# A change to a kernel

A Trainium2 kernel in raw Bass. Each change is traced through the code before it is run; then its result is given, and at the end why.

## The inputs

From the reference program:

~~~python
D_MODEL = 1024
BATCH = 1
SEQ = 1024
DEPTH = 2
CONV_WIDTH = D_MODEL // 2
CONV_HEADS = 8
CONV_K = 3
POOL_WIDTH = D_MODEL // 2
POOL_WINDOWS = (2, 4, 8, 16)
POOL_GROUPS = len(POOL_WINDOWS)
POOL_GROUP_DIM = POOL_WIDTH // POOL_GROUPS
MIX_WIDTH = CONV_WIDTH + POOL_WIDTH
IN_COLS = 4 * CONV_WIDTH + 2 * POOL_WIDTH
NORM_EPS = 1e-6
DEPTH_2 = 1
CHUNK = 64
Q_BLOCK = 128
GMLP_BLOCK = 128
A_GROUPS = 4
A_GDIM = 64
A_WIDTH = A_GROUPS * A_GDIM
B_HEADS = 4
B_QK_DIM = 64
B_V_DIM = 2 * B_QK_DIM
B_WIDTH = B_HEADS * B_V_DIM
C_HEADS = 4
C_HEAD_DIM = 64
C_WIDTH = C_HEADS * C_HEAD_DIM
IDX_HEADS = 8
IDX_DIM = 32
TOPK_MAX = 256
MIX_WIDTH_2 = A_WIDTH + B_WIDTH + C_WIDTH
FFN_HIDDEN = -(-8 * D_MODEL // (3 * 256)) * 256
OFF_A_U = 0
OFF_A_V = OFF_A_U + A_WIDTH
OFF_B_Q = OFF_A_V + A_WIDTH
OFF_B_K = OFF_B_Q + B_HEADS * 2 * B_QK_DIM
OFF_B_V = OFF_B_K + B_HEADS * 2 * B_QK_DIM
OFF_C_Q = OFF_B_V + B_WIDTH
OFF_C_K = OFF_C_Q + C_WIDTH
OFF_C_V = OFF_C_K + C_WIDTH
def setup_inputs(seed=0):
    out = dict(first_inputs(seed))
    for name, value in second_inputs(seed + 1).items():
        if name != "x":
            out[name + "_2"] = value
    return out
def setup_inputs(seed=0):
    import zlib
    import numpy as np
    out = dict(_drawn_inputs(seed))
    spreads = {}
    factors = {'gmlp_b_s_2': 3.404,
     'gmlp_ln_g_2': 7.49,
     'gmlp_ln_b_2': 37.571,
     'lam_q1_2': 4.993,
     'lam_k1_2': 3.666,
     'lam_k2_2': 3.278,
     'diff_subln_g_2': 5.303,
     'ln1_b_2': 2.675,
     'ln2_b_2': 2.84}
    for name, (base, spread) in spreads.items():
        noise = np.random.default_rng([zlib.crc32(name.encode()), seed]).standard_normal(out[name].shape)
        drawn = base * np.exp(spread * noise) if base else spread * noise
        out[name] = jnp.asarray(drawn.astype(out[name].dtype))
    for name, factor in factors.items():
        out[name] = (out[name] * factor).astype(out[name].dtype)
    return out
~~~

## The kernel

This version passes the check below. Parts that the changes do not touch are left out, as marked.

~~~python
import math
from contextlib import ExitStack, contextmanager
import concourse.bass as bass
from concourse import mybir
FP32 = mybir.dt.float32
FP32R = mybir.dt.float32r
INT32 = mybir.dt.int32
BF16 = mybir.dt.bfloat16
ALU = mybir.AluOpType
ACT = mybir.ActivationFunctionType
AX = mybir.AxisListType
P = 128
D = 1024
T = 1024
KT = D // P
TT = T // P
HALF = 512
LAYERS = 2
CW = D // 2
# ... lines 20 to 24 left out
P1_ROLES = 6
SPLIT = 4
P1_LOOP = 2 * P1_ROLES
P1_UNITS = P1_ROLES * CB + P1_ROLES
# ... lines 29 to 47 left out
FFN = -(-8 * D // (3 * 256)) * 256
# ... lines 49 to 110 left out
class Again:
    def __init__(self, sem, base):
        self.sem, self.base = sem, base
    def at(self, n):
        return self.sem, self.base + n
# ... lines 116 to 129 left out
def loop(eng, count, tally=None, per=0):
    start = tally.n if tally else 0
    with eng.Fori(0, count) as i:
# ... lines 133 to 135 left out
    if tally:
        assert tally.n - start == per, (tally.n - start, per)
        tally.n, tally.off = start + per * count, 0
def build(nc, x, c, w_ada, b_ada, g_pre, w_in, w_conv, w_pool, pool_scale, w_out, g_post,
# ... lines 140 to 150 left out
    w_ada_v = w_ada.rearrange("l (p t) n -> l p t n", t=KT)
    with ExitStack() as ctx:
# ... lines 153 to 303 left out
        bank = [ctx.enter_context(nc.psum_tensor(f"pair{i}", [P, T], FP32)) for i in range(4)]
# ... lines 305 to 309 left out
        x_tile = [sem(f"x_tile{t}") for t in range(TT)]
        scale_loaded = [sem(f"scale_loaded{t}") for t in range(KT)]
        shift_loaded = x_tile
# ... lines 313 to 329 left out
        late_used, late_col, late_taken = sem("late_used"), sem("late_col"), sem("late_taken")
# ... lines 331 to 348 left out
        UL = P1_UNITS + 2 * KT
# ... lines 350 to 389 left out
            Again(row_summed, 2 + 2 * LP), Again(row_copied, 2 + 2 * LP), Again(ada_col, 3 + 2 * LP), Again(iq_copied, 2))
        f_kept, f_loaded = Again(x_kept, 32), [Again(s_, 48) for s_ in vw_loaded]
        bits_done, cand_ready, signs_done = sem("bits_done"), sem("cand_ready"), sem("signs_done")
        sign_cols = slice(len(COUNT_TILES), N_TS)
        cT_done, c_hi, c_lo, obT_done, ob_normed = (sem(n) for n in (
            "cT_done", "c_hi", "c_lo", "obT_done", "ob_normed"))
        cT_bank = bank[3][:, HALF + CH * CD:T].rearrange("p (b t) -> p b t", b=2)
        def o_nat(i):
            if i < TT // 2:
                return av_nat[:, 2 * i:2 * i + 2, :]
            return proj[:, S_BQ + i - TT // 2, 0:HALF].rearrange("p (a c) -> p a c", a=2)
        def keys(i):
            return P * (i + 1)
        def half(a):
            return slice(a * HALF, (a + 1) * HALF)
        def x_square(k):
            return (u_buf, conv, gate_buf, cu[:, TAPS - 1:])[k // 2][:, half(k % 2)]
        def tiles(a):
            return slice(a * TT // 2, (a + 1) * TT // 2)
        def staged(t):
            if t >= TT // 2:
                return act_region[:, 2 * FG + t - TT // 2, :]
            return tail[:, t, :] if t < 3 else silu_buf[:]
        def squared(t):
            o = (f_buf[:], rstd2_diag[:], w_raw[0][:].rearrange("p k c -> p (k c)"),
# ... lines 415 to 421 stand in the diff
            return o_ss[:, t, c_:c_ + 1]
        GATE, UP = U_GU % 2, (U_GU + 1) % 2
        def t_block(a, n):
            return a[:, 2 * n:2 * n + 2, :].rearrange("p a (h t) -> p (a h) t", h=2)
        T_HI = [t_block(f_hi, n) for n in range(3)] + [act_hi[:, 0:KB, half(1)]]
        T_LO = [t_block(f_lo, n) for n in range(3)] + [act_lo[:, 0:KB, half(1)]]
        T_RAW = [t_raw[:, KB * n:KB * (n + 1), :] for n in range(3)] + [act_region[:, KT:KT + KB, half(1)]]
        T4, T1, T2, T3 = range(4)
        def x1_block(a, k0, h):
            return a[:, k0:k0 + KB, half(h)]
        M_ACT = [(x1_block(act_hi, 0, 0), x1_block(act_lo, 0, 0)), (T_HI[T4], T_LO[T4]),
                 (x1_block(act_hi, KB, 0), x1_block(act_lo, KB, 0)), (T_HI[T1], T_LO[T1]), (T_HI[T2], T_LO[T2]),
                 (x1_block(act_hi, KB, 1), x1_block(act_lo, KB, 1)), (T_HI[T3], T_LO[T3])]
        M_T = (None, T4, None, T1, T2, None, T3)
        M_BANK = (0, 3, 0, 1, 2, 1, 2)
        M_MORE = (2, 5, 6)
        def m_weight(hi, i):
            if i < 3:
                return (early_hi if hi else early_lo)[:, i]
            slot, at = divmod(i - 3, 2)
            return (w_hi if hi else w_lo)[slot][:, KB * at:KB * (at + 1), :]
        def m_source(i):
            if i < 3:
                slot, at = ((GATE, 0), (UP, 1), (GATE, 1))[i]
                return w_raw[slot][:, KB * at:KB * (at + 1), :]
            return w_sum[:, i - 3]
        def quarter(p, b):
            return bank[2 * (p % 2) + b // 2][:, half(b % 2)]
        def p1_buf(p):
            return rstd2_diag[:, half(p % 2)]
        def down_weight(hi, a, n):
            if a < 2:
                return (early_hi if hi else early_lo)[:, a, 0:n]
            return (w_hi if hi else w_lo)[(U_DOWN + a) % 2][:, 0:n]
        def f_tile(hi, f):
            g = max(n for n in range(len(GROUPS)) if F_AT[n] <= f)
            k = f - F_AT[g]
            if g == 0:
                return (act_hi if hi else act_lo)[:, 2 * k:2 * k + 2, half(0)]
            a = ((f_hi, f_lo), (act_hi, act_lo))[1 - g % 2][0 if hi else 1]
            return a[:, k, :].rearrange("p (h t) -> p h t", h=2)
        def down_tiles(a):
            return GROUPS[a // KT]
        def u_blocks(l):
            return l * UL + P1_LOOP + 2
        def u_out(l):
# ... lines 468 to 484 stand in the diff
            if n == 4:
                return (spare_hi if hi else spare_los[g // BLOCKS])[:]
            return (w_hi if hi else w_lo)[n // 2][:, KB * (n % 2):KB * (n % 2 + 1), :]
        def b_total(g):
            n, at = SLOT_OF[g % BLOCKS], KB * (1 - g // BLOCKS)
            return wpool_sb[:, at:at + KB, :] if n == 4 else w_total[:, KB * n:KB * (n + 1), :]
        def b_raw(row, part):
            return w_raw[row][:, KB * part:KB * (part + 1), :]
        def b_source(i):
            return ((0, 0), (1, 1), (0, 1))[i]
        def b_free(eng, p, i):
            g = MS * p + i
            n = g % BLOCKS
            if SLOT_BEFORE[n] is not None:
                eng.wait_ge(*b_done.at(g - n + SLOT_BEFORE[n] + 1))
            elif SLOT_OF[n] < 4:
                eng.wait_ge(unit_done, 2 + u_blocks(p // LP) - 1 + SLOT_OF[n] // 2)
        def b_landed(eng, p, row):
            eng.wait_ge(raw_loaded[row], 16 * ((u_blocks(p // LP) + 2 * (p % LP)) // 2 + 1))
        def y_half(b, n):
            return b[:, half(n)]
        def d_halves(*units):
            return [u[:, half(n)] for u in units for n in range(2)]
        D_HI = {T4: d_halves(d_sq[:, 0], d_sq[:, 1]), T1: d_halves(d_sq[:, 2], d_y[:, 7]),
                T2: d_halves(d_y[:, 3], d_u[:]), T3: [act_hi[:, k, half(1)] for k in range(KB)]}
# ... lines 510 to 529 left out
        ADA_EARLY = 2
# ... lines 531 to 534 left out
        def _(sp):
            for t in range(TT):
                sp.dma_start(yT[:, t, :], x[0, t * P:(t + 1) * P, :]).then_inc(x_tile[t], 16)
            for t in range(KT):
                sp.dma_start(act_region[:, t, :], w_ada_v[0, :, t, D:2 * D]).then_inc(scale_loaded[t], 16)
            def load(u, slot, src):
                sp.wait_ge(hi_ready, 1 + u)
                sp.wait_ge(lo_ready, 1 + u)
                sp.dma_start(w_raw[slot][:], src).then_inc(raw_loaded[slot], 16)
            def load_in(l, u, slot, j, r):
                load(u, slot, w_in_v[l, :, :, bass.ds(ROLE_AT[r] + j * P, P)])
            def w_in_of(l, j, r):
                return w_in_v[l, :, :, ROLE_AT[r] + j * P:ROLE_AT[r] + (j + 1) * P]
            def blocks_used(p):
                sp.wait_ge(*b_summed.at(4 * p + 4))
                sp.wait_ge(*b_hi.at(MS * p + 3))
                sp.wait_ge(*b_lo.at(MS * p + 3))
            def load_blocks(p):
                for row, r in enumerate(PAIR_ROLES[kind_of(p)]):
                    l = p // LP
                    if p % LP:
                        blocks_used(p - 1)
                    else:
                        sp.wait_ge(hi_ready, 1 + u_blocks(l) + row)
                        sp.wait_ge(lo_ready, 1 + u_blocks(l) + row)
                    sp.dma_start(w_raw[row][:], w_in_of(l, turn_of(p) - CB * l, r)).then_inc(raw_loaded[row], 16)
# ... lines 561 to 579 stand in the diff
                    sp.wait_ge(*b_done.at(BLOCKS))
                    sp.dma_start(wpool_sb[:, CB:, :], w_pool[1].rearrange("g c d -> c g d")).then_inc(small_loaded, 16)
                load(l * UL + P1_UNITS + n, n % 2, w_out_v[l, :, :, n % KT * P:(n % KT + 1) * P])
            for l in range(LAYERS):
                for q in range(P1_LOOP):
                    if l == 0 and q == 1:
                        for t in range(KT):
                            sp.wait_ge(x_tile[t], 16)
                            sp.dma_start(act_region[:, KT + t, :], w_ada_v[0, :, t, 0:D]).then_inc(shift_loaded[t], 16)
                    if l == 0 and q == 2:
                        sp.dma_start(wpool_sb[:, 0:CB, :], w_pool[0].rearrange("g c d -> c g d")).then_inc(small_loaded, 16)
                    load_in(l, l * UL + q, q % 2, 0, HALF_ORDER[q // P1_ROLES][q % P1_ROLES])
                for row, r in enumerate(PAIR_ROLES[0]):
                    load(u_blocks(l) - 2 + row, row, w_in_of(l, 1, r))
                for p in range(LP * l, LP * (l + 1)):
                    load_blocks(p)
                for n in range(2 * KT):
                    load_out(l, n)
                    for m in LATE_LOAD[l].get(n, ()):
                        load_late(l, m)
                    if l == LAYERS - 1 and n in (KT + 2, KT + 3):
                        s_ = n - KT - 2
                        sp.wait_ge(late_col, 5)
                        sp.wait_ge(y_conv, 1 + CB * LAYERS)
                        sp.wait_ge(y_pool, 1 + CB * LAYERS)
# ... lines 605 to 711 left out
            for q in range(KT):
                if q >= 2:
                    load_down(N_DOWN + q)
                if q == 1:
                    sp.wait_ge(f_hi_done, FB)
                    sp.wait_ge(f_lo_done, FB)
                    sp.dma_start(g_row[:], ln2_g.broadcast_to([P, D])).then_inc(rows_loaded, 16)
                    sp.dma_start(b_row[:], ln2_b.broadcast_to([P, D])).then_inc(rows_loaded, 16)
# ... lines 720 to 733 left out
        def _(pool):
# ... lines 735 to 737 left out
            own.did(g.affine_select(out=identity[:], in_=identity[:], compare_op=ALU.not_equal, fill=1.0,
                                    base=0, pattern=[[-1, P]], channel_multiplier=1))
# ... lines 740 to 749 left out
            own.did(g.iota(iota_t[:], pattern=[[1, 16]], base=1, channel_multiplier=0,
# ... lines 751 to 753 left out
            own.did(g.iota(bit_no[:], pattern=[[-1, 32]], base=BITS - 1, channel_multiplier=0))
# ... lines 755 to 761 left out
            for n in range(KT):
                s_, t = divmod(n, KT)
                l, third = divmod(ADA_EARLY + s_, 3)
                if n >= 2:
                    pool.wait_ge(late_used, n - 1)
                pool.dma_start(late_piece[n % 2][:], w_ada_v[l, :, t, third * D:(third + 1) * D])\
                    .then_inc(late_loaded[n % 2], 16)
            pool.wait_ge(late_used, KT)
# ... lines 770 to 813 left out
            g.iota(dist_bias[:], pattern=[[-1, T]], base=T - P, channel_multiplier=1,
# ... lines 815 to 844 left out
        def _(act):
# ... lines 846 to 866 left out
            for t in range(TT):
                act.wait_ge(x_tile[t], 16)
# ... lines 869 to 877 left out
            def hi_next(base, j, per, r):
                act.wait_ge(unit_done, 1 + base + per * j + r + 2)
                s_ = (base + r) % 2
                act.wait_ge(raw_loaded[s_], j * (8 * per) + 16 * ((base + r) // 2 + 2))
# ... lines 882 to 885 left out
            def in_hi(l, a, ks):
                for k in ks:
                    act.wait_ge(t_ready, (2 * l + a) * KT + k + 1)
                    A(act_hi[:, k, half(a)], yT[:, k, half(a)], ACT.Identity, bias=mod[:, l, k:k + 1]).then_inc(s_hi, 1)
# ... lines 890 to 910 left out
            def role(l, j, r, split=False):
                n = CB * l + j
                if r == 0:
                    act.wait_ge(c_used, 1 + n)
                    A(u_buf[:], bank[0][:], ACT.Copy).then_inc(u_copied, 1)
                if r == 3:
                    act.wait_ge(y_conv, 1 + n)
                    A(gate_buf[:], bank[3][:], ACT.Silu).then_inc(gate_done, 1)
                if r == 4:
                    act.wait_ge(mixed, 1 + n)
                    A(wpool_now, wpool_sb[:, bass.ds(CB * l + j, 1), :].rearrange("p a d -> p (a d)"),
                      ACT.Copy).then_inc(wpool_ready, 1)
                    act.wait_ge(pooled, 1 + n)
                    if split:
                        A(p_buf[:, PAD + HALF:], bank[0][:, half(1)], ACT.Copy).then_inc(p_copied, 1)
                    else:
                        A(p_buf[:, PAD:], bank[0][:], ACT.Copy).then_inc(p_copied, 1)
                if r == 5:
                    act.wait_ge(y_pool, 1 + n)
                    if split:
                        act.wait_ge(gp_half, 2 * l + 1)
                        A(gp_buf[:, half(0)], gp_buf[:, half(0)], ACT.Silu).then_inc(gp_half, 1)
                        A(gp_buf[:, half(1)], bank[1][:, half(1)], ACT.Silu).then_inc(gp_done, 1)
                    else:
                        A(gp_buf[:], bank[1][:], ACT.Silu).then_inc(gp_done, 1)
# ... lines 936 to 1018 left out
            def block_turns(l):
# ... lines 1020 to 1024 left out
                role(l, 1, 0)
# ... lines 1026 to 1073 left out
            in_hi(0, 0, range(KT))
            for l in range(LAYERS):
                base, out0 = l * UL, l * UL + P1_UNITS
                for q in range(P1_ROLES):
                    hi_at(base + q + 2)
# ... lines 1079 to 1082 left out
                    if l == 0 and q in (1, 2):
                        in_hi(0, 1, range(4 * (q - 1), 4 * q))
# ... lines 1085 to 1093 left out
                    if l and q == 3:
                        root(4, 1)
                    if l and q == 4:
                        in_hi(1, 1, range(3))
                    if l and q == 5:
                        in_hi(1, 1, range(3, KT))
                act.wait_ge(small_loaded, 16 * (l + 1))
                for q, r in enumerate(HALF_ORDER[1]):
                    hi_at(base + P1_ROLES + q + 2)
                    role(l, 0, r, split=True)
                block_turns(l)
                own.did(A(table[:], ones[:, 0:1], ACT.Sqrt))
                for d in range(KT):
                    hi_at(out0 + d + 2)
                    o_taken(l, 0, d)
                    if d < 2:
                        y_hi(l, 1, range(4 * d, 4 * d + 4))
                for d in range(KT):
                    hi_at(out0 + KT + d + 2)
                    o_taken(l, 1, d)
                    if d == 0:
                        root(1 if l == 0 else 5, 0)
                    if l == 0 and d in (1, 2):
                        x_squares(0, range(4 * (d - 1), 4 * d))
                    if l == 0 and d == 2:
# ... lines 1119 to 1126 stand in the diff
                        act.dma_start(x_mid[:, :, half(0)], xT[:, :, half(0)]).then_inc(x_kept, 16)
                    if l and d in (4, 5):
                        act.wait_ge(vw_loaded[d - 4], 16)
                        A(vw_hi[:, 4 * (d - 4):4 * (d - 3), :], vw_raw[:, 4 * (d - 4):4 * (d - 3), :], ACT.Copy)\
                            .then_inc(vw_hi_done, 1)
            def b_leave(t):
                if t == 0:
                    act.wait_ge(x_kept, 16)
                act.wait_ge(vc_done, t + 1)
                A(bv_nat[:, t, :], bank[0][:, half(t % 2)], ACT.Copy).then_inc(vc_copied, 1)
            b_leave(0)
            root(6, 1)
            b_leave(1)
            x_hi(1, range(4))
            b_leave(2)
            x_hi(1, range(4, KT))
            b_leave(3)
            def v_hi(g, s_):
                act.wait_ge(vw_loaded[s_], 48)
                act.wait_ge(vc_done, TT)
                A(vw_hi[:, 4 * s_:4 * s_ + 4, :], vw_raw[:, 4 * s_:4 * s_ + 4, :], ACT.Copy).then_inc(vw_hi_done, 1)
            hi_next(U_IDX, 0, 2, 0)
            A(index_tmp, bank[2][0:64, :], ACT.Copy).then_inc(ik_copied, 1)
            for g in range(4):
                A(proj[32 * g:32 * g + 32, S_IK, :], bank[2][0:32, :], ACT.Copy).then_inc(ik_copied, 1)
# ... lines 1152 to 1230 left out
            def exps(item):
                n = keys(item // ITEMS)
                last = pairs_of(item)[-1]
                for m in range(2):
                    act.wait_ge(ttr_done, 2 * last + m + 1)
# ... lines 1236 to 1471 left out
        def _(dve):
            v = nc.vector
            own = Tally(dve, dve_own)
            for s_ in (c_used, y_conv, pooled, y_pool, f_mul, late_taken):
# ... lines 1476 to 1487 left out
            own.did(v.tensor_scalar(rstd_col[:], rstd_col[:], 1.0 / D, RMS_EPS, ALU.mult, ALU.add))
            v.reciprocal(rstd_col[:], rstd_col[:]).then_inc(var_ready, 1)
            def rooted(chain, a):
                dve.wait_ge(stat_done, chain)
                r = rstd_col[:, tiles(a)]
                own.did(v.tensor_scalar(r, bank[3][:, a * HALF:a * HALF + TT // 2], 1.0 / D, RMS_EPS,
# ... lines 1494 to 1497 left out
            def ada_add(acc, piece, t, used, first=0):
                if t == first:
                    i = v.tensor_scalar(acc[:], piece, c_col[:, t:t + 1], None, ALU.mult)
                else:
                    i = v.scalar_tensor_tensor(acc[:], piece, c_col[:, t:t + 1], acc[:], ALU.mult, ALU.add)
                i.then_inc(used, 1)
            def scale_add(n):
                t = SCALE_SUMS[n]
                dve.wait_ge(scale_loaded[t], 16)
                ada_add(ada_sum, act_region[:, t, :], t, ada_used, SCALE_SUMS[0])
                dve.wait_ge(ada_used, n + 1)
            def shift_add(n):
                t = SHIFT_SUMS[n]
                dve.wait_ge(shift_loaded[t], 32)
                ada_add(shift_sum, act_region[:, KT + t, :], t, ada_used, SHIFT_SUMS[0])
# ... lines 1513 to 1526 left out
            dve.wait_ge(lam_loaded, 16 * 4)
            for m in range(2):
                own.did(v.tensor_tensor(lam_rows[:, 2 * m, :], lam_rows[:, 2 * m, :], lam_rows[:, 2 * m + 1, :],
                                        ALU.mult))
                own.did(v.tensor_reduce(lam[:, m:m + 1], lam_rows[:, 2 * m, :], AX.X, ALU.add))
            dve.sem_inc(par_ready, 1)
            own.did(v.reciprocal(win_fix[:], win_fix[:]))
            shift_add(0)
            mod_all = mod[:].rearrange("p l n -> p (l n)")
            dve.wait_ge(ada_col, 1)
            own.did(v.tensor_tensor(mod_all[:, KT:2 * KT], scale_cols, params[:, ROW_B_ADA + KT:ROW_B_ADA + 2 * KT],
                                    ALU.add))
            def pre(l):
                own.did(v.scalar_tensor_tensor(pre_gain[:, l], mod[:, l, KT:2 * KT], 1.0,
                                               params[:, ROW_G_PRE + l * KT:ROW_G_PRE + (l + 1) * KT],
                                               ALU.add, ALU.mult))
            def post(l):
                own.did(v.tensor_tensor(post_gain[:, l], mod[:, l, 2 * KT:3 * KT],
                                        params[:, ROW_G_POST + l * KT:ROW_G_POST + (l + 1) * KT], ALU.mult))
            pre(0)
            def late_pieces(j, ts):
                for t in ts:
                    dve.wait_ge(late_loaded[t % 2], j * (8 * KT) + 16 * (t // 2 + 1))
                    ada_add(late_sum, late_piece[t % 2][:], t, late_used)
                    dve.wait_ge(late_used, j * KT + t + 1)
# ... lines 1552 to 1558 stand in the diff
                at = (ADA_EARLY + s_) * KT
                v.tensor_tensor(mod_all[:, at:at + KT], late_columns[s_], params[:, ROW_B_ADA + at:ROW_B_ADA + at + KT],
                                ALU.add).then_inc(late_taken, 1)
                dve.wait_ge(late_taken, s_ + 2)
            def lo_at(u):
                dve.wait_ge(hi_ready, 1 + u + 2)
                v.tensor_tensor(w_lo[u % 2][:], w_raw[u % 2][:], f32(w_hi[u % 2][:]), ALU.subtract)\
                    .then_inc(lo_ready, 1)
            def lo_next(base, j, per, r):
                dve.wait_ge(hi_ready, 1 + base + per * j + r + 4)
                s_ = (base + r) % 2
                v.tensor_tensor(w_lo[s_][:], w_raw[s_][:], f32(w_hi[s_][:]), ALU.subtract)\
                    .then_inc(lo_ready, 1)
            def in_scale(l, a, ks):
                dve.wait_ge(rstd_spread, 1 + a if l == 0 else (4, 6)[a])
                for k in ks:
                    v.scalar_tensor_tensor(yT[:, k, half(a)], xT[:, k, half(a)], pre_gain[:, l, k:k + 1],
                                           bank[2][:, half(a)], ALU.mult, ALU.mult).then_inc(t_ready, 1)
            def in_lo(l, a, ks):
                for k in ks:
                    dve.wait_ge(s_hi, (4 * l + a) * KT + k + 1)
                    v.scalar_tensor_tensor(act_lo[:, k, half(a)], yT[:, k, half(a)], mod[:, l, k:k + 1],
                                           f32(act_hi[:, k, half(a)]), ALU.add, ALU.subtract).then_inc(s_lo, 1)
            def y_lo(l, a, ks):
                for k in ks:
# ... lines 1584 to 1603 left out
            def role(l, j, r, between=None, step=None):
                n = CB * l + j
                def col(row):
                    return params[:, bass.ds(row + j, 1)]
                if r == 1 and step != 1:
                    dve.wait_ge(u_copied, n + 1)
                    v.tensor_tensor(cu[:, TAPS - 1:], bank[1][:], u_buf[:], ALU.mult).then_inc(c_used, 1)
                if r == 1 and step != 0:
                    dve.wait_ge(c_used, 1 + n + 1)
                    tap = ROW_CONV + l * TAPS * CB
                    own.did(v.tensor_scalar(conv[:], cu[:, 0:T], col(tap), None, ALU.mult))
                    for k in range(1, TAPS):
                        own.did(v.scalar_tensor_tensor(conv[:], cu[:, k:k + T], col(tap + k * CB), conv[:],
                                                       ALU.mult, ALU.add))
                if r == 2:
                    v.tensor_tensor(conv[:], bank[2][:], conv[:], ALU.mult).then_inc(b_used, 1)
                    dve.wait_ge(b_used, n + 1)
                if r == 3:
                    dve.wait_ge(gate_done, 1 + n + 1)
                    v.tensor_tensor(yT[:, bass.ds(j, 1), :].rearrange("p a t -> p (a t)"), conv[:], gate_buf[:],
                                    ALU.mult).then_inc(y_conv, 1)
                if r == 4:
                    dve.wait_ge(p_copied, 1 + n + 1)
                    own.did(v.tensor_tensor(win_a[:, PAD:], p_buf[:, PAD:], p_buf[:, PAD - 1:PAD - 1 + T], ALU.add))
                    src, dst = win_a, win_b
                    for k in range(len(WINDOWS) - 1):
                        s = 2 << k
                        own.did(v.scalar_tensor_tensor(dst[:, PAD:], src[:, PAD - s:PAD - s + T],
                                                       win_on[:, k, bass.ds(j, 1)], src[:, PAD:],
                                                       ALU.mult, ALU.add))
                        src, dst = dst, src
                        if between and k == 1:
                            between()
                    own.did(v.tensor_tensor(src[:, PAD:PAD + 16], src[:, PAD:PAD + 16],
                                            win_fix[:, bass.ds(j, 1), :].rearrange("p a t -> p (a t)"), ALU.mult))
                    v.scalar_tensor_tensor(win_a[:, PAD:], src[:, PAD:], win_inv[:, bass.ds(j, 1)], p_buf[:, PAD:],
                                           ALU.mult, ALU.subtract).then_inc(pooled, 1)
                    dve.wait_ge(pooled, 1 + n + 1)
                if r == 5:
                    dve.wait_ge(gp_done, 1 + n + 1)
                    dve.wait_ge(mixed, 1 + n + 1)
                    v.scalar_tensor_tensor(yT[:, bass.ds(CB + j, 1), :].rearrange("p a t -> p (a t)"), bank[2][:],
                                           col(ROW_PSCALE + l * CB), gp_buf[:], ALU.mult, ALU.mult)\
                        .then_inc(y_pool, 1)
                    if l == 0:
                        late_take(0)
# ... lines 1650 to 1756 left out
            def block_turns(l):
# ... lines 1758 to 1768 left out
                role(l, 1, 1, step=0)
# ... lines 1770 to 1780 left out
                for p in range(first, final + 1):
                    last = p == final
# ... lines 1783 to 1794 left out
                    else:
                        role(l, 1, 1, step=1)
                    b_second(p)
                    if last:
# ... lines 1799 to 1801 left out
                    if kind_of(p) == 2:
                        if last:
# ... lines 1804 to 1806 left out
                    if not last:
# ... lines 1808 to 1810 left out
                lo_at(u_out(l))
                y1_lo(l, KT - 2)
                row2_sums(final)
                lo_at(u_out(l) + 1)
# ... lines 1815 to 1820 left out
            lo_at(0)
# ... lines 1822 to 1826 left out
            in_lo(0, 0, range(4))
            lo_at(1)
            in_lo(0, 0, range(4, KT))
            for l in range(LAYERS):
                base, out0 = l * UL, l * UL + P1_UNITS
                if l == 0:
                    for q in range(P1_ROLES):
                        lo_at(base + q + 2)
                        if q == 0:
                            in_scale(0, 1, range(KT))
                        if q in (1, 2):
                            in_lo(0, 1, range(4 * (q - 1), 4 * q))
                        if q >= 3:
                            late_pieces(0, range(2 * (q - 3), 2 * (q - 2)))
                else:
                    lo_at(base + 2)
                    rooted(3, 1)
                    dve.wait_ge(*x_again.at(32))
                    y_normed(0, 1, range(2))
                    lo_at(base + 3)
                    y_normed(0, 1, range(2, 6))
                    lo_at(base + 4)
                    y_normed(0, 1, range(6, KT))
                    lo_at(base + 5)
                    rooted(4, 1)
                    in_scale(1, 1, range(2))
                    for k in range(2, KT):
                        in_lo(1, 1, range(k - 2, k - 1))
                        in_scale(1, 1, range(k, k + 1))
                        if k == 2:
                            lo_at(base + 6)
                        if k == 4:
                            lo_at(base + 7)
                    in_lo(1, 1, range(KT - 2, KT))
# ... lines 1861 to 1874 stand in the diff
                if l == 0:
# ... lines 1876 to 1883 stand in the diff
                    for m in LATE_AT[l].get(d, ()):
                        late_add(m)
                for d in range(KT):
                    if l and d == 0:
                        late_take(3)
                        post(1)
                    lo_at(out0 + KT + d + 2)
                    if d == 0:
                        rooted(1 if l == 0 else 5, 0)
                        dve.wait_ge(*x_again.at(16 * (2 * l + 1)))
                        y_normed(l, 0, range(2))
                    if d == 1:
                        y_normed(l, 0, range(2, 6))
                    if d == 2:
                        y_normed(l, 0, range(6, KT))
                    for m in LATE_AT[l].get(KT + d, ()):
                        late_add(m)
                    if l == 0:
# ... lines 1902 to 1915 stand in the diff
                        if d in (5, 6):
                            s_ = d - 5
                            dve.wait_ge(vw_hi_done, 1 + s_)
                            v.tensor_tensor(vw_lo[:, 4 * s_:4 * s_ + 4, :], vw_raw[:, 4 * s_:4 * s_ + 4, :],
                                            f32(vw_hi[:, 4 * s_:4 * s_ + 4, :]), ALU.subtract).then_inc(vw_lo_done, 1)
            rooted(6, 1)
            dve.wait_ge(*x_again.at(64))
            for k in range(KT):
                y_normed(1, 1, range(k, k + 1))
                if k >= 2:
                    x_lo(1, range(k - 2, k - 1))
            x_lo(1, range(KT - 2, KT))
            dve.wait_ge(lam_exp, 1)
            own.did(v.tensor_tensor(lam[:, 0:1], lam[:, 1:2], lam[:, 0:1], ALU.subtract))
            own.did(v.tensor_scalar(lam[:, 0:1], lam[:, 0:1], LAM_INIT, None, ALU.subtract))
            own.did(v.tensor_scalar(sub_gain[:], params2[:, ROW2_SUB:N_ROWS2], 1.0 - LAM_INIT, None, ALU.mult))
            own.did(v.memset(bit_val[:], 1))
            own.did(v.tensor_tensor(bit_val[:, 0:BITS], bit_val[:, 0:BITS], bit_no[:, 0:BITS],
                                    ALU.logical_shift_left))
            lo_next(U_IDX, 0, 2, 0)
            dve.wait_ge(iwT_done, 1)
            v.tensor_scalar(index_w[:], bank[3][:, 0:TT * 64].rearrange("p (t c) -> p t c", c=64)[:, :, ID:ID + IH],
                            (IH * ID) ** -0.5, None, ALU.mult).then_inc(iw_ready, 1)
            dve.wait_ge(iw_ready, 1)
            m = 0
# ... lines 1941 to 2172 left out
            def ln_center(a, ks):
                dve.wait_ge(mean_mm, a + 1)
                for k in ks:
                    v.scalar_tensor_tensor(z[:, k, half(a)], bank[2][:, half(a)], -1.0 / D, z[:, k, half(a)],
                                           ALU.mult, ALU.add).then_inc(xc_ready, 1)
            def ln_root(a):
                dve.wait_ge(var_mm, a + 1)
                r = rstd_col[:, tiles(a)]
                own.did(v.tensor_scalar(r, bank[3][:, a * HALF:a * HALF + TT // 2], 1.0 / D, LN_EPS,
# ... lines 2182 to 2200 left out
            for d in range(KT):
                lo_at(U_OUT2 + d + 2)
# ... lines 2203 to 2205 left out
            for d in range(KT):
                lo_at(U_OUT2 + KT + d + 2)
# ... lines 2208 to 2224 left out
            lo_at(U_FFN + 2)
            ln_center(1, range(KT))
            lo_at(U_FFN + 3)
# ... lines 2228 to 2233 left out
            lo_at(U_FFN + 4)
            for k in range(2, KT):
                x1_lo(1, range(k - 2, k - 1))
                ln_scale(1, range(k, k + 1))
                if k == 4:
                    lo_at(U_FFN + 5)
# ... lines 2240 to 2329 left out
            lo_at(U_FFN + SPLIT + 2)
# ... lines 2331 to 2333 left out
            lo_at(U_FFN + SPLIT + 3)
# ... lines 2335 to 2414 left out
            def mean_of(t):
                if t < TT // 2:
                    dve.wait_ge(out_copied, TT // 2 + t + 1)
                    v.tensor_scalar(out_stat(t, NEG_MEAN), out_stat(t, SUM_1), -1.0 / D, None, ALU.mult).then_inc(out_mean, 1)
                else:
                    dve.wait_ge(tile_added, 2 * (t - TT // 2) + 2)
                    v.tensor_scalar(out_stat(t, NEG_MEAN), out_stat(t, SUM_2), out_stat(t, SUM_1), -1.0 / D,
                                    ALU.add, ALU.mult).then_inc(out_mean, 1)
            def var_of(t):
                dve.wait_ge(out_sq, MEANS.index(t) + 1)
                own.did(v.tensor_scalar(out_stat(t, RSTD), out_stat(t, RSTD), 1.0 / D, LN_EPS, ALU.mult, ALU.add))
                v.reciprocal(out_stat(t, RSTD), out_stat(t, RSTD)).then_inc(out_var, 1)
            def out_norm(t, parts=1):
                dve.wait_ge(rows_loaded, 32)
                dve.wait_ge(out_rstd, MEANS.index(t) + 1)
                w = D // parts
# ... lines 2431 to 2469 left out
        def _(pe):
# ... lines 2471 to 2474 left out
            def x_turn(t):
                pe.wait_ge(x_tile[t], 16)
# ... lines 2477 to 2481 left out
            def piece_row(o, t, src, last=False):
                for h in range(2):
                    i = mm(o[0:1, half(h)], c_col[:, t:t + 1], src[:, half(h)], start=t == 0, stop=last)
# ... lines 2485 to 2515 left out
            def token_cols(src, o, a, first, last):
                for t in range(TT // 2):
                    i_ = mm(o[:, a * HALF + t:a * HALF + t + 1], src[:, a * HALF + t * P:a * HALF + (t + 1) * P],
                            ones[:, 0:1], start=first and t == 0, stop=last and t == TT // 2 - 1)
# ... lines 2520 to 2614 left out
            def mixing(l, j):
# ... lines 2616 to 2623 left out
                if l == 0:
                    pe.wait_ge(late_used, (j + 1) * KT)
                    pe.wait_ge(gate_done, 1 + n + 1)
                    columns(late_sum, bank[3]).then_inc(late_col, 1)
            def y_stat(l, a, chain):
                if a:
                    pe.wait_ge(late_taken, 4 + l)
# ... lines 2631 to 2634 left out
            def late_row(s_):
                pe.wait_ge(late_used, (s_ + 1) * KT)
                columns(late_sums[s_], late_columns[s_]).then_inc(late_col, 1)
# ... lines 2638 to 2645 left out
            def in_product(p, i):
# ... lines 2647 to 2651 left out
                if p % LP == 0:
                    if i == 0:
                        pe.wait_ge(y_pool, first)
                    if i == 1:
                        pe.wait_ge(gate_done, first)
                        pe.wait_ge(late_taken, 2)
# ... lines 2658 to 2737 left out
            for l in range(LAYERS):
                base, out0 = l * UL, l * UL + P1_UNITS
                for q, r in enumerate(HALF_ORDER[0]):
# ... lines 2741 to 2749 left out
                    half_product(base + q, r % SPLIT, r // SPLIT, (lambda k, low: split_at(4 * l * KT, k, low)) if q == 0 else None,
# ... lines 2751 to 2759 left out
                for q, r in enumerate(HALF_ORDER[1]):
                    if l and q < 2:
                        if q == 0:
                            pe.wait_ge(p_half, l + 1)
                            half_pair(base + P1_ROLES, (r % SPLIT, HALF_ORDER[1][1] % SPLIT), 1,
                                      lambda k, low: split_at((4 * l + 1) * KT, k, low),
                                      second=lambda: pe.wait_ge(gp_half, 2 * l + 1))
                        continue
                    if r == 4:
                        pe.wait_ge(p_half, l + 1)
                    if r == 1:
                        pe.wait_ge(gp_half, 2 * l + 1)
                    if r == 0:
                        pe.wait_ge(p_copied, 1 + CB * l + 1)
                    if r == 5:
                        pe.wait_ge(c_used, 1 + CB * l + 1)
                    half_product(base + P1_ROLES + q, r % SPLIT, 1,
                                 (lambda k, low: split_at((4 * l + 1) * KT, k, low)) if q == 0 else None)
                mixing(l, 0)
                block_turns(l)
                pe.wait_ge(p_copied, 1 + CB * l + CB)
                for d in range(KT):
                    if d == 1:
                        pe.wait_ge(gp_done, 1 + CB * l + CB)
                    if d >= 2:
                        pe.wait_ge(o_copied, 2 * l * KT + d - 1)
                    if d < 2:
# ... lines 2787 to 2800 stand in the diff
                    if d == 1:
                        chain_spread = lambda: spread(0, 3 if l == 0 else 7)
                    if l == 0 and d in (3, 4):
                        chain_spread = (lambda: x_stat(0, 2)) if d == 3 else (lambda: x_stat(0, 6))
# ... lines 2805 to 2814 stand in the diff
                        spread(0, 4)
            def v_chunk(n, between=(), middle=None):
                g, t = divmod(n, TT)
                o = bank[g][:, half(t % 2)]
                if n < 2:
                    pe.wait_ge(o_copied, 4 * KT - 1)
                else:
                    pe.wait_ge(vc_copied, n - 1 if n <= TT + 1 else TT + 2 * (n - 1 - TT))
                for k in range(KT):
                    if n == 0:
                        split_at(SP_X, k, False)
                    if t == 0 and k % 4 == 0:
                        pe.wait_ge(vw_hi_done, 2 * g + k // 4 + 1)
                        pe.wait_ge(vw_lo_done, 2 * g + k // 4 + 1)
                    if middle and k == KT // 2:
                        middle()
                    for c_, (x_, w) in enumerate(((act_hi, vw_hi), (act_hi, vw_lo), (act_lo, vw_hi))):
                        if n == 0 and c_ == 2:
                            split_at(SP_X, k, True)
                        i_ = mm(o, x_[:, k, t * P:(t + 1) * P], w[:, k, :], start=(k == 0 and c_ == 0),
                                stop=(k == KT - 1 and c_ == 2))
                    if k == KT - 1:
                        i_.then_inc(vc_done, 1)
                    for k_, n_ in between:
# ... lines 2839 to 3168 left out
def kernel(**inputs):
# ... lines 3170 to 3178 left out
    out = nc.dram_tensor("out", (1, T, D), FP32, kind="ExternalOutput").ap()
    build(nc, *args, out)
    return run_bass_kernel_spmd(nc, [arrays], core_ids=[0]).results[0]["out"]
~~~

## The check

Each version is built for the chip and then run in the instruction-level simulator with its race detector on. The run must end, and the outputs must be finite and agree with the reference within bounds. A version can fail by a data race, a semaphore race, a deadlock, NaN or inf, wrong values, a read of memory that it has not written, or a refusal by the build. The simulator fills memory that was never written with NaN and refuses most reads of bytes that still belong to an earlier tile.

## Change 1, to the kernel above

~~~diff
--- before.py
+++ after.py
@@ -415,7 +415,7 @@
                  w_raw[1][:].rearrange("p k c -> p (k c)"))[t // 2]
             return o[:, half(t % 2)].bitcast(BF16)
         def wl_there(f):
-            return x_tile[f], 16 * (3 + LATE // LATE_RING)
+            return x_tile[f], 16 * (3 + LATE_SLOT.count(f))
         def late_square(k):
             return (f_buf[:, half(0)], f_buf[:, half(1)], rstd2_diag[:, half(0)])[k - ON_DVE]
         def out_stat(t, c_):
@@ -468,17 +468,17 @@
             return u_blocks(l) + 2 * LP
         def last_of(l):
             return LP * (l + 1) - 1
-        LATE = 3 * KT
-        LATE_RING = 6
-        LATE_AT = ({1: (0, 1), 2: (2, 3), 3: (4, 5), 4: (6, 7), 5: (8, 9), 6: (10, 11), 7: (12, 13), KT + 2: (14, 15)},
-                   {1: (16, 17), 2: (18,), 3: (19, 20), 4: (21,), 5: (22, 23)})
-        LATE_LOAD = ({2: (0, 1), 3: (2, 3), 4: (4, 5), 6: (6, 7), 7: (8, 9), 8: (10, 11), 9: (12, 13), 10: (14, 15)},
-                     {3: (16, 17), 4: (18, 19), 5: (20, 21), 6: (22,), 7: (23,)})
+        LATE_SLOT = [0, 1, 2, 3, 4, 5, 0, 1, 2, 3, 4, 5, 2, 3, 4, 2, 0, 1, 2, 3, 4, 5, 0, 1]
+        LATE_AT = ({2: (0, 1), 3: (2, 3), 4: (4, 5), 5: (6, 7), 6: (8, 9), 7: (10, 11),
+                    KT + 2: (12, 13), KT + 3: (14,), KT + 4: (15,)},
+                   {2: (16, 17), 3: (18, 19), 4: (20, 21), 5: (22, 23)})
+        LATE_LOAD = ({2: (0, 1), 3: (2, 3), 4: (4, 5), 7: (6, 7), 8: (8, 9), 9: (10, 11), KT + 3: (12, 13), KT + 4: (14,),
+                      KT + 7: (15,)}, {3: (16, 17), 4: (18, 19), 5: (20, 21), 7: (22, 23)})
         late_ring = [conv[:], gate_buf[:], win_a[:, PAD:], win_b[:, PAD:], p_buf[:, PAD:], u_buf[:]]
         late_sums = [late_sum, cu[:, TAPS - 1:], gp_buf, gp_buf]
-        late_columns = [bank[3][:, a * HALF:a * HALF + KT] for a in (0, 0, 1, 1)]
+        late_columns = [bank[3][:, a * HALF + t:a * HALF + t + KT] for a, t in ((0, 0), (1, 0), (1, KT), (1, 0))]
         def late_ready(m):
-            return x_tile[m % LATE_RING], 16 * (3 + m // LATE_RING)
+            return x_tile[LATE_SLOT[m]], 16 * (3 + LATE_SLOT[:m].count(LATE_SLOT[m]))
         Y_ORDER = (0, 1, 2, 4, 5, 6, 7, 3)
         def b_slot(hi, g):
             n = SLOT_OF[g % BLOCKS]
@@ -561,19 +561,20 @@
             def load_late(l, m):
                 s_, t = divmod(KT + m, KT)
                 layer, third = divmod(ADA_EARLY + s_, 3)
-                if m >= LATE_RING:
-                    sp.wait_ge(late_used, KT + m - LATE_RING + 1)
+                if LATE_SLOT[m] in LATE_SLOT[:m]:
+                    last = max(i for i in range(m) if LATE_SLOT[i] == LATE_SLOT[m])
+                    sp.wait_ge(late_used, KT + last + 1)
                 sp.wait_ge(y_conv, 1 + CB * (l + 1))
                 sp.wait_ge(y_pool, 1 + CB * (l + 1))
-                sp.dma_start(late_ring[m % LATE_RING], w_ada_v[layer, :, t, third * D:(third + 1) * D])\
+                sp.dma_start(late_ring[LATE_SLOT[m]], w_ada_v[layer, :, t, third * D:(third + 1) * D])\
                   .then_inc(late_ready(m)[0], 16)
             def load_out(l, n):
                 if n < 2:
                     blocks_used(last_of(l))
                     sp.dma_start(w_raw[n][:], w_out_v[l, :, :, n * P:(n + 1) * P]).then_inc(raw_loaded[n], 16)
                     return
-                if n in (KT, KT + 3):
-                    a = half(n // (KT + 1))
+                if n in (KT + 1, KT + 5):
+                    a = half(n // (KT + 2))
                     sp.wait_ge(*b_done.at(MS * last_of(l) + 5))
                     sp.dma_start(xT[:, :, a], x_one[:, :, a]).then_inc(x_again.sem, 16)
                 if l == 0 and n == KT:
@@ -1119,8 +1120,8 @@
                         act.dma_start(x_one[:, :, half(0)], xT[:, :, half(0)]).then_inc(x_stored.sem, 16)
                     if l == 0 and d == 3:
                         root(2, 0)
-                    if l == 0 and d in (4, 5):
-                        in_hi(1, 0, range(4 * (d - 4), 4 * (d - 3)))
+                    if l == 0 and d in (6, 7):
+                        in_hi(1, 0, range(4 * (d - 6), 4 * (d - 5)))
                     if l and d in (1, 2):
                         x_hi(0, range(4 * (d - 1), 4 * d))
                     if l and d == 2:
@@ -1552,7 +1553,7 @@
             def late_add(m):
                 s_, t = divmod(KT + m, KT)
                 dve.wait_ge(*late_ready(m))
-                ada_add(late_sums[s_], late_ring[m % LATE_RING], t, late_used)
+                ada_add(late_sums[s_], late_ring[LATE_SLOT[m]], t, late_used)
                 dve.wait_ge(late_used, KT + m + 1)
             def late_take(s_):
                 dve.wait_ge(late_col, s_ + 2)
@@ -1861,14 +1862,14 @@
                 dve.wait_ge(s_lo, (4 * l + 2) * KT)
                 own.did(v.tensor_tensor(ln_b_diff[:], mod[:, l, KB:KT], mod[:, l, 0:KB], ALU.subtract))
                 for q, r in enumerate((4, None, 1, 2, 3, 5)):
-                    if l == 0 or q != 1:
+                    if q != 1:
                         lo_at(base + P1_ROLES + q + 2)
                     if r == 3:
                         y_diffs(l, 0)
                         dve.wait_ge(*y_diff.at(4 * KB * l + 4))
                     if r == 5:
                         y_diffs(l, 1)
-                    role(l, 0, r, (lambda: lo_at(base + P1_ROLES + 3)) if l and q == 0 else None)
+                    role(l, 0, r, (lambda: lo_at(base + P1_ROLES + 3)) if q == 0 else None)
                     if l == 0 and r is None:
                         late_pieces(0, range(6, KT))
                 block_turns(l)
@@ -1876,8 +1877,6 @@
                     dve.wait_ge(late_taken, 2)
                     post(0)
                 for d in range(KT):
-                    if l == 0 and d == KT - 1:
-                        late_take(1)
                     lo_at(out0 + d + 2)
                     if d < 2:
                         y_lo(l, 1, range(4 * d, 4 * d + 4))
@@ -1902,14 +1901,14 @@
                         if d == 3:
                             rooted(2, 0)
                         if d == 4:
+                            late_take(1)
+                        if d == 6:
                             late_take(2)
                             pre(1)
                             in_scale(1, 0, range(6))
-                        if d == 5:
+                        if d == 7:
                             in_scale(1, 0, range(6, KT))
-                            in_lo(1, 0, range(4))
-                        if d == 6:
-                            in_lo(1, 0, range(4, KT))
+                            in_lo(1, 0, range(KT))
                     else:
                         if d in (2, 3):
                             x_lo(0, range(4 * (d - 2), 4 * (d - 1)))
@@ -2787,14 +2786,14 @@
                         if d == 1:
                             out1_pair(l)
                         continue
-                    if l == 0 and d == KT - 2:
-                        late_row(1)
                     half_product(out0 + d, d % 2, 0, (lambda k, low: split_at((4 * l + 2) * KT, k, low)) if d == 0 else None)
                 pe.wait_ge(y_pool, 1 + CB * l + CB)
                 pe.wait_ge(gate_done, 1 + CB * l + CB)
-                if l:
-                    late_row(3)
+                late_row(1 + 2 * l)
                 for d in range(KT):
+                    if l == 0 and d == 6:
+                        pe.wait_ge(late_taken, 3)
+                        late_row(2)
                     if d >= 2:
                         pe.wait_ge(o_copied, (2 * l + 1) * KT + d - 1)
                     chain_spread = None
@@ -2805,10 +2804,7 @@
                     half_product(out0 + KT + d, d % 2, 1, (lambda k, low: split_at((4 * l + 3) * KT, k, low)) if d == 0 else None,
                                  between=chain_spread)
                     if d == 0:
-                        pe.wait_ge(late_taken, 3)
                         y_stat(l, 0, 1)
-                    if l == 0 and d == 3:
-                        late_row(2)
                     if l == 0 and d in (2, 3):
                         x_stat(0, 4 * (d - 2))
                     if l == 0 and d == 4:
~~~

### Trace

1. Inventory, in diff order.
 - `wl_there`: its threshold on `x_tile[f]` now uses `LATE_SLOT.count(f)`.
 - Tables: slot list, add times and load times are new. `late_columns` for pieces 1 and 2 become `bank[3]` columns 512..519 and 520..527. `late_ready` counts per slot.
 - SP: the slot-reuse wait on `late_used` is computed from the list. The `xT` reloads move from n=8,11 to n=9,13.
 - ACT: `in_hi(1, 0, ..)` moves from d=4,5 to d=6,7.
 - DVE: `late_add` uses the slot list. `lo_at(base + 9)` moves inside role 4 for layer 0 too. `late_take(1)` moves to second-loop d=4, take 2 to d=6, and `in_scale`/`in_lo` to d=6,7.
 - PE: `late_row(1)` moves after the first loop and `late_row(2)` to d=6 behind `late_taken >= 3`. The wait on `late_taken` before `y_stat(l, 0, 1)` goes.

2. Slot counts. Slot 0 has m=0,6,16,22; slot 1 has 1,7,17,23; slot 2 has 2,8,12,15,18; slot 3 has 3,9,13,19; slot 4 has 4,10,14,20; slot 5 has 5,11,21. That makes 24. Each `x_tile` starts with 16 (x) and 32 (shift). The first late load reaches 48, which is `16 * (3 + 0)`. For m=15 three earlier uses give 96, and the fifth load of slot 2 gives 112. `wl_there(2)` then wants 128 and `wl_there(5)` wants 96, each one load beyond the late ones, just as the old 112 followed four late loads ending at 96. The counts agree.

3. Could two DMAs on one `x_tile` be in flight together? Slot reuse waits for `late_used >= KT + last + 1`. For m=6 that is 9, for m=12 it is 17, for m=15 (last=12) 21, for m=18 (last=15) 24, and for m=22 (last=16) 25. The add of `last` had waited for its landing, so the earlier DMA is complete and its slot read. This covers both the semaphore and the WAR.

4. Layer 0 load order against adds. Load of unit n needs hi and lo of n-2; DVE at first-loop d performs lo of unit d+2.
 - m=0,1 load at n=2, added at d=2.
 - m=6,7 load after `load_out(0,7)`, which needs lo(5) from d=3; added at d=5.
 - m=8,9 at n=8 need lo(6) from d=4; added at d=6.
 - m=10,11 at n=9 need lo(7) from d=5; added at d=7.
 - m=12,13 at n=11 need lo(9) from d=7; added at second d=2.
 - m=14 at n=12 needs lo(10) from second d=0; added at d=3.
 - m=15 at n=15 needs lo(13) from second d=3, and is added at d=4, right after lo(14), whose load came earlier.
 That last one is tightest and still has no cycle.

5. Layer 1: m=16,17 at n=3, added d=2; 18,19 at n=4, d=3; 20,21 at n=5, d=4; 22,23 at n=7, needing lo(5) from d=3 and `late_used` 25, 26 from d=2, added at d=5. `late_row(3)` needs 32, reached at d=5. It closes.

6. Do squares overwrite ring buffers? `x_square` uses `u_buf`, `conv`, `gate_buf` and `cu`, written by ACT at second d=1,2. Slots 0, 1 and 5 finish at first-loop d=5 and d=7. Pieces 12..15 use only slots 2,3,4: `win_a`, `win_b`, `p_buf`. The partial sum in `cu` is read by `late_row(1)` before `y_stat(l, 0, 1)` on PE; `rooted(1, 0)` waits `stat_done`, and normalisation precedes the squares. The Trainium skill's TensorE page says MATMULs complete in program order, so `cu` has been read. No printed line shows another writer of slots 2..4 in that window.

7. PSUM. `late_row(1)` follows the `y_pool` and `gate_done` waits and writes the second half of `bank[3]`, a different 2 KiB bank from `y_stat`/`x_stat` with a=0. Removing `late_taken >= 3` before `y_stat(l, 0, 1)` is therefore harmless: piece 1 no longer shares that bank. `late_row(2)` does share a bank with piece 1's columns; the Trainium skill on PSUM makes a write beside a read there a collision. `pe.wait_ge(late_taken, 3)` orders it after `late_take(1)`. `y_stat` with a=1 waits `late_taken` 4 + l, after take 2 (layer 0) or 3 (layer 1).

8. Does PE d=6 deadlock? It wants `late_used >= 24` (m=15, DVE d=4) and `late_taken >= 3` (take 1, same d=4). Take 1 wants `late_col >= 3` from the row before the second loop. DVE d=4 wants hi(14), which needs only unit 12, PE d=4. DVE d=6 starts with lo(16), whose hi waits for unit 14, issued just after `late_row(2)`; then take 2 finds `late_col` 4. No circle.

9. Layer 1 preparation. ACT d=6 performs hi(16) before `in_hi` 0..3; DVE scales 0..5 at d=6. ACT d=7 performs hi(17) before `in_hi` 4..7; DVE performs lo(17), scales 6 and 7, then all of `in_lo`. Hi(16) waits on lo here no further than lo(14), which its load needs; hi(17) needs lo(15) for its load and, queued behind `in_hi` 0..3, the scales that follow lo(16). `mod` for shift comes from take 1 and `pre(1)` from take 2, both ahead of use. PE in this loop reads half 1 of the activations, so half 0 is free.

10. `in_scale(1, 0, ..)` reads `bank[2]` half 0 until d=7, after lo(16). Could layer 1's first product write that bank? It waits on `split_at`, but the first hi term could start after k=0. Whether it is bank 2 depends on `HALF_ORDER[0]`, left out. Only role 2 writes there. A later role cannot start before unit 16 ends, and that needs every `s_lo`, all after `in_scale`. The printed lines show no collision.

11. `lo_at(base + 9)` inside role 4 for layer 0: ACT reaches hi(9) after its own half copy of p, waiting for unit 7. PE unit 7 is role 1 or another second-place role, with no need of `pooled`; `gp_half` 1 comes from the first half. Order of lo is 8, 9, 10, no duplicate. Pieces 6,7 follow at q=1, before `mixing(0, 0)` needs 8.

12. Reloads: 9//10=0 and 13//10=1 choose halves 0 and 1. DVE second d=0 performs lo(10), whose load follows the n=9 reload; half 1 is wanted only at `x_again.at(32)` or 64. Both are issued later than before, so WAR only gains room, and x_one half 0 is rewritten by ACT only after normalisation.

13. Weighing: the riskiest new access is `late_row(2)` beside piece 1 in one bank, closed by `pe.wait_ge(late_taken, 3)`; the residual doubt is `bank[2]` in step 10. The forecast is a pass.

Verdict before the run: it passes the check (chance of passing: 77 in 100).

### Result

The version passed the check.

## Why change 1 passed

A near version failed with a data race:

~~~text
PsumBankConflict: PSUM bank conflict (core 0): DVE READ(pair3) and the earlier PE WRITE(pair3) both use PSUM bank 7, partitions 0-31, and nothing orders them: the earlier instruction is PE instruction #1576 and engine DVE is only synchronized with PE instructions through #1547.
Prior Instruction I-11194 :  PE Matmult out=[dt.float32@pair3_set+523:[[1024, 128], [1, 1]]] in=[dt.float32@ones_set:[[128, 128], [1, 1]], dt.float32@gp_buf_set+384:[[1024, 128], [1, 128]]] start_tensor_calc=True stop_tensor_calc=True tile_size=(128, 128) tile_position=(0, 0) 
[cut]
~~~

From that version to this one:

~~~diff
--- before.py
+++ after.py
@@ -2793,4 +2793,5 @@
                 for d in range(KT):
                     if l == 0 and d == 6:
+                        pe.wait_ge(late_taken, 3)
                         late_row(2)
                     if d >= 2:
~~~

The easiest place to break is PSUM bank 7, the second half of `bank[3]`. The new `late_columns` puts piece 1 at columns 512 to 519 and piece 2 at 520 to 527. `late_row(2)` on PE needs only `late_used` at 24. DVE reaches that with m=15 at second-loop d=4, and then at once runs `late_take(1)`, which reads columns 512 to 519. Disjoint columns do not help. The Trainium skill's PSUM page makes any two engines on one bank and quadrant at one time a collision.

The deciding line is `pe.wait_ge(late_taken, 3)` before `late_row(2)`. The first take leaves `late_taken` at 2 and take 1 raises it to 3, so the write starts after the read. It cannot deadlock: take 1 needs `late_col` 3, which `late_row(1)` gives before the loop.

The near version lacks exactly that line. Its message names a PE matmul writing `pair3_set+523`, column 3 of piece 2, from `gp_buf`, the sum for piece 2. It gives the DVE side only as `DVE READ(pair3)` in bank 7; that read is likely `late_take(1)`. Before the change, the wait ahead of `y_stat(l, 0, 1)` had ordered the two.

The trace in hindsight. The forecast was right. Step 7 decided it: it names `late_row(2)` beside piece 1 in one bank and the wait on `late_taken` 3. Step 8 adds that no circle forms. Step 10 rested on the left-out `HALF_ORDER[0]`, and step 11 took its `gp_half` claim from unseen lines; the pass settles both doubts for the simulator only. A chip run is not run.

To carry over. When column pieces are moved into one PSUM bank and an older wait is removed, check that each PE write there waits for the DVE read of the previous piece, not only for its own operands: disjoint columns of one bank still collide.
